# Two-layer trunk with recurrent, attention and convolution mixers and feed-forward layers

A Trainium2 kernel in Tile, and a series of changes to it. Each change is traced through the code, then its result is given.

The kernel keeps the activations in SBUF and runs `L` = 2 layers, each with three token mixers (a chunked recurrence in `thread_r`, latent attention in `thread_m`, a 31-tap convolution in `thread_c`), an output projection and a dense or expert feed-forward part. The mixers are Python generators, and `drive` takes one step of one generator at a time, so their instructions are traced interleaved, each thread at its own saved priority. When a step yields a view, `drive` also issues two matmuls on it at a priority offset of `WOFF`, into the scratch bank `wb`, to keep TensorE busy. Most weights arrive by DMA through `wtile`, are split into high and low float32r parts, and are multiplied with three matmuls in `mm3`. PSUM is shared out by tags with one or two slots each, and Tile orders all engines from each tile's access history and from the release of each slot.

## The inputs

The reference program's inputs, by name, type and shape:

~~~text
x: float32 [1, 256, 1024]
c: float32 [1, 1024]
positions: int32 [1, 256]
ada_w: float32 [1024, 6144]
ada_b: float32 [6144]
ada_layer_bias: float32 [2, 6144]
norm1_g: float32 [2, 1024]
norm2_g: float32 [2, 1024]
w_in: float32 [2, 1024, 1952]
w_out: float32 [2, 1024, 1024]
conv_w: float32 [2, 31, 256]
conv_b: float32 [2, 256]
conv_ln_g: float32 [2, 256]
conv_ln_b: float32 [2, 256]
mla_q_norm_g: float32 [2, 256]
mla_w_uq: float32 [2, 256, 768]
mla_kv_norm_g: float32 [2, 128]
mla_w_ukv: float32 [2, 128, 1024]
qk_norm_q: float32 [2, 96]
qk_norm_k: float32 [2, 96]
rwkv_mu: float32 [2, 1024]
rwkv_w0: float32 [2, 256]
rwkv_w_up: float32 [2, 64, 256]
rwkv_a0: float32 [2, 256]
rwkv_a_up: float32 [2, 64, 256]
rwkv_g_up: float32 [2, 128, 256]
rwkv_k_k: float32 [2, 256]
rwkv_k_a: float32 [2, 256]
rwkv_r_k: float32 [2, 4, 64]
rwkv_ln_g: float32 [2, 256]
rwkv_ln_b: float32 [2, 256]
ffn_w_gate: float32 [1, 1024, 2816]
ffn_w_up: float32 [1, 1024, 2816]
ffn_w_down: float32 [1, 2816, 1024]
moe_router: float32 [1, 1024, 8]
moe_w_gate: float32 [1, 8, 1024, 3584]
moe_w_up: float32 [1, 8, 1024, 3584]
moe_w_down: float32 [1, 8, 3584, 1024]
~~~

## The kernel

This version passes the check below. Parts that the changes do not touch are left out, as marked.

~~~python
import math
from contextlib import ExitStack
import concourse.bass as bass
import concourse.tile as tile
from concourse import mybir
from concourse._compat import with_exitstack
F32 = mybir.dt.float32
F32R = mybir.dt.float32r
BF16 = mybir.dt.bfloat16
I32 = mybir.dt.int32
AF = mybir.ActivationFunctionType
OP = mybir.AluOpType
AX = mybir.AxisListType
PSUM = bass.MemoryType.PSUM
P = 128
T = 256
D = 1024
KD = 8
L = 2
NE = 8
FF = 2816
NFF = FF // 256
MFF = 3584
NG = MFF // 512
RMS_EPS = 1e-6
LN_EPS = 1e-5
GN_EPS = 64e-5
CK = 31
RING = 3
CONV_V = (13, 13)
DEPTH_H = 3
WARM = 2
WOFF = 100000
EXTRA = 5
ADA_P = 3
ADA_B = 2
WSPLIT = 2
SCHED = (((0, 1.0, 0), (6, 1.6, 0), (6, 2.0, 0), (0, 1.6, 0)), ((0, 1.0, 0), (6, 1.6, 0), (6, 2.0, 0), (0, 1.6, 0)))
DEC = math.exp(-0.5)
MID = 63
_VEC = [("cw", 62), ("cb", 2), ("clg", 2), ("clb", 2),
# ... lines 42 to 47 left out
NV = _o
_CST = [("mA", 256), ("mcum", 129), ("lev", 160), ("id32", 32), ("hones", 2), ("ifr", 16)]
_CSM = [("iota", 128), ("mlo", 64), ("mhi", 64)]
# ... lines 51 to 54 left out
NC_ = _o
NCM = 256
RN = ("lo", "kT", "rT", "vT")
@with_exitstack
def trunk(ctx: ExitStack, tc: tile.TileContext, A, out, dbg=None, stop=None, soff=0):
    nc = tc.nc
    V, S, G, PE = nc.vector, nc.scalar, nc.gpsimd, nc.tensor
    cst = ctx.enter_context(tc.tile_pool(name="cst", bufs=1))
    big = ctx.enter_context(tc.tile_pool(name="big", bufs=1))
    spl = ctx.enter_context(tc.tile_pool(name="spl", bufs=3))
    sm = ctx.enter_context(tc.tile_pool(name="sm", bufs=2))
    dr = ctx.enter_context(tc.tile_pool(name="dr", bufs=1, space=bass.MemoryType.DRAM))
    ring = ctx.enter_context(tc.tile_pool(name="ring", bufs=RING))
    ps = ctx.enter_context(tc.tile_pool(name="ps", bufs=1, space=PSUM))
    PB = {"mm": 2, "at": 2, "r0": 1, "r1": 1, "pt": 1, "cv": 1}
    FREE4 = ("r0", "r1", "pt", "cv")
    rot = [0]
    def bank(tag, shape, name):
        if tag is None:
            tag = FREE4[rot[0] % 4]
            rot[0] += 1
        return ps.tile(shape, F32, tag=tag, name=name, bufs=PB[tag])
    def dump(name, ap):
        if dbg and name in dbg:
            nc.sync.dma_start(dbg[name], ap)
    extra = [None, 0]
    wcnt = [0]
    def wtile(src, n):
        i = wcnt[0] % (RING + extra[1])
        wcnt[0] += 1
        pool = ring if i < RING else extra[0]
        w = pool.tile([P, 2048], F32, tag="w", name="w", bufs=RING if i < RING else extra[1])
        nc.sync.dma_start(w[:, :n], src)
        return w
    def set_extra(pool, n):
        extra[0], extra[1] = pool, n
        wcnt[0] = 0
    def phase_pool(name):
        return tc.tile_pool(name=name, bufs=1, side="right", reuse_waits="tile")
    cB = big.tile([P, D], F32, tag="cB", name="cB")
    nc.sync.dma_start(cB, A["c"].to_broadcast([P, D]))
    x = big.tile([P, 2, D], F32, tag="x", name="x")
    idt = cst.tile([P, P], F32, name="idt")
    vec = cst.tile([P, L, NV], F32, name="vec")
    adab = cst.tile([P, 48], F32, name="adab")
    hold = []
    posi = cst.tile([P, 2], I32, name="posi")
    router = cst.tile([P, KD, NE], F32, name="router")
# ... lines 103 to 106 left out
    def load_consts():
        cs = big.tile([P, D], F32, tag="cs", name="cs")
        hold.append(cs)
        nc.sync.dma_start(cs[:, :NC_], A["cst"])
        cf = sm.tile([P, T], F32, tag="F", name="cf")
        nc.sync.dma_start(cf[:, :P], A["caus"])
        V.tensor_copy(causb, cf[:, :P])
        nc.sync.dma_start(posi, A["pos"])
        nc.sync.dma_start(router, A["router"])
    def C(n):
        o, w = CO[n]
        return hold[0][:, o:o + w]
    def vc(l, n, j=0, w=1):
        return vec[:, l, VO[n][0] + j:VO[n][0] + j + w]
    ident = idt
    mhalf = cst.tile([P, 32], F32, name="mhalf")
    G.memset(mhalf, -0.5)
    ones = cst.tile([P, P], F32, name="ones")
    G.memset(ones, 1.0)
    o256 = cst.tile([P, P], F32, name="o256")
    G.memset(o256, 1.0 / 256.0)
    identb = cst.tile([P, P], BF16, name="identb")
    V.tensor_copy(identb, ident)
    causb = cst.tile([P, P], BF16, name="causb")
    half = cst.tile([P, L, 6], F32, name="half")
    omu = cst.tile([P, L, 8], F32, name="omu")
    nkk = cst.tile([P, L, 2], F32, name="nkk")
    nka = cst.tile([P, L, 2], F32, name="nka")
    oka = cst.tile([P, L, 2], F32, name="oka")
    gq = cst.tile([P, L, 2], F32, name="gq")
# ... lines 137 to 145 left out
    def powmh(out_, in_, n):
        G.tensor_tensor(out_, in_, mhalf[:in_.shape[0], :n], OP.pow)
    cond = cst.tile([P, 48], F32, name="cond")
    mod = cst.tile([P, L, 48], F32, name="mod")
    bias = cst.tile([P, L, 48], F32, name="bias")
    g32 = cst.tile([P, L, 16], F32, name="g32")
# ... lines 152 to 156 left out
    silu = big.tile([P, D], F32, tag="gate", name="silu")
# ... lines 158 to 161 left out
    def cond_tile(w, j, every):
        acnt[0] += 1
        if every and acnt[0] % every == 0:
            for hf in range(2):
                c_ = slice(hf * 512, (hf + 1) * 512)
                G.tensor_tensor(w[:, c_], w[:, c_], cB[:, c_], OP.mult)
            S.activation(w, w, AF.Copy, accum_out=cond[:, j:j + 1])
        else:
            V.scalar_tensor_tensor(w, w, 1.0, cB, OP.mult, OP.mult, accum_out=cond[:, j:j + 1])
    def mods(l, a, b):
        V.tensor_tensor(mod[:, l, a:b], cond[:, a:b], bias[:, l, a:b], OP.add)
        for i, j in ((0, 8), (1, 32)):
            if a <= j < b:
                V.tensor_tensor(mod[:, l, j:j + 8], mod[:, l, j:j + 8], g32[:, l, 8 * i:8 * i + 8], OP.mult)
    def ada_rest(mx):
        for j in range(16, 48):
            w = mx.tile([P, D], F32, tag="adw", name="adw", bufs=ADA_B)
            nc.sync.dma_start(w, A["ada"][j])
            cond_tile(w, j, ADA_P)
            if j % 8 == 7:
                mods(0, j - 7, j + 1)
            yield
        mods(1, 0, 48)
    def gate_row(l, a, tag):
        t_ = big.tile([P, D], F32, tag=tag, name="g" + tag)
        for hf in range(2):
            pb = bank("cv", [P, 4, P], "pgate")
            for k in range(4):
                j = a + 4 * hf + k
                PE.matmul(pb[:, k], mod[:, l, j:j + 1].to_broadcast([P, P]), ident, start=True, stop=True)
            S.copy(t_[:, hf * 512:(hf + 1) * 512], pb.rearrange("p a b -> p (a b)"))
        return t_
    ang = cst.tile([P, 2, 16], F32, name="ang")
    cosT = cst.tile([P, 2, 16], F32, name="cosT")
    sinT = cst.tile([P, 2, 16], F32, name="sinT")
    def rope_tables():
        posf = cst.tile([P, 2], F32, name="posf")
# ... lines 199 to 201 left out
        n = cst.tile([P, 2, 16], F32, name="rn")
        ni = cst.tile([P, 2, 16], I32, name="rni")
        nh = cst.tile([P, 2, 16], F32, name="rnh")
# ... lines 205 to 222 left out
        PI = 3.1415925
# ... lines 224 to 228 left out
    def splitw(src, n=1024, shape=None, eng=None, pool=None):
        pool = pool or spl
        wh = pool.tile([P, 1024], F32R, tag="wh", name="wh", bufs=3)
        wl = pool.tile([P, 1024], F32R, tag="wl", name="wl", bufs=3)
        h = wh[:, :n]
        lo = wl[:, :n]
        if shape is not None:
            h = h.rearrange("p (a b) -> p a b", a=shape[0])
            lo = lo.rearrange("p (a b) -> p a b", a=shape[0])
        S.copy(h, src)
        (eng or V).tensor_tensor(lo, src, h.bitcast(F32), OP.subtract)
        return h, lo
    def mm3(o, aH, aL, bH, bL, start, stop):
        PE.matmul(o, aH, bH, start=start, stop=False)
        PE.matmul(o, aH, bL, start=False, stop=False)
        PE.matmul(o, aL, bH, start=False, stop=stop)
    def squares(xn, ss, t, hf):
        c_ = slice(hf * 512, (hf + 1) * 512)
        S.activation(xn[:, t, c_], x[:, t, c_], AF.Square, accum_out=ss[:, t, hf:hf + 1])
    def norm_front(xn, ss):
        rs = sm.tile([P, 2], F32, tag="rs", name="rs")
# ... lines 250 to 262 left out
    def modulate(out_, in_, l, a, k, act=False):
        g, sh = mod[:, l, a + 8 + k:a + 9 + k], mod[:, l, a + k:a + k + 1]
        if act or k % 2:
            S.activation(out_, in_, AF.Identity, scale=g, bias=sh)
        else:
            V.tensor_scalar(out_, in_, g, sh, OP.mult, OP.add)
    def norm_k(xT, l, a, k, hH, hL, act=False):
        F = sm.tile([P, T], F32, tag="F", name="F")
        modulate(F, xT[k // 2][:, k % 2], l, a, k, act)
        S.copy(hH[:, k], F)
        V.tensor_tensor(hL[:, k], F, hH[:, k].bitcast(F32), OP.subtract)
    def new_xn():
        return big.tile([P, 2, D], F32, tag="xn", name="xn"), sm.tile([P, 2, 2], F32, tag="ss", name="ss")
    def new_h():
        return (big.tile([P, KD, T], F32R, tag="hH", name="hH"), big.tile([P, KD, T], F32R, tag="hL", name="hL"))
    wsc = [0]
    def wsel():
        wsc[0] += 1
        return G if WSPLIT and wsc[0] % WSPLIT == 0 else V
    def proj256(w, hH, hL, name):
        w = w.rearrange("p (k c) -> p k c", k=KD)
        pu = bank("mm", [P, 2, T], name)
        for h in range(2):
            WH, WL = splitw(w[:, :, h * P:(h + 1) * P], 1024, (KD, P), wsel())
            for k in range(KD):
                mm3(pu[:, h], WH[:, k], WL[:, k], hH[:, k], hL[:, k], k == 0, k == KD - 1)
        return pu
    def rproj(l, xT, hH, hL, mx):
        puR = [bank(tg, [P, 2, T], "puR") for tg in ("mm", "mm", "at", "at")]
        wr = None
        if l == 0:
            w2 = mx.tile([P, 4, D], F32, tag="MT", name="w2")
        def stage(j):
# ... lines 296 to 299 left out
            elif i < 6:
                w = mx.tile([P, D], F32, tag="adw", name="adw", bufs=ADA_B)
            else:
                tg = ("smA", "cs")[i - 6]
                w = big.tile([P, D], F32, tag=tg, name=tg)
            nc.sync.dma_start(w, A["ada"][j])
            cond_tile(w, j, 0)
        for k in range(KD):
# ... lines 308 to 315 left out
            WH, WL = splitw(wr[:, (k % 2) * D:(k % 2 + 1) * D], eng=G if l == 0 else wsel())
# ... lines 317 to 325 left out
    def mixers(l, hH, hL, puR, mx):
# ... lines 327 to 329 left out
        def rbank(shape, name):
            rr[0] += 1
            return bank(("r0", "r1")[rr[0] % 2], shape, name)
        def thread_r():
            smA = big.tile([P, D], F32, tag="smA", name="smA")
            nc.sync.dma_start(smA, A["smA"][l])
            lbB = mx.tile([P, T], F32, tag="lbB", name="lbB")
            nc.sync.dma_start(lbB, A["lnb"][l:l + 1].to_broadcast([P, T]))
            u = {}
            for nm, i, pu in zip(RN, (3, 1, 0, 2), puR):
                ut = mx.tile([P, 2, T], F32, tag=nm, name=nm)
# ... lines 341 to 349 left out
            tw = mx.tile([P, T], F32, tag="tw", name="tw")
# ... lines 351 to 355 left out
            th1 = mx.tile([P, 2, T], F32, tag="th1", name="th1")
# ... lines 357 to 360 left out
            na = mx.tile([P, 2, T], F32, tag="na", name="na")
# ... lines 362 to 366 left out
            kkn = mx.tile([P, 2, T], F32, tag="kkn", name="kkn")
            sq = mx.tile([P, 2, T], F32, tag="sq", name="sq")
# ... lines 369 to 376 left out
            rs = mx.tile([P, 8], F32, tag="krs", name="krs")
            V.tensor_scalar(rs, psS[:, :8], 1e-24, None, OP.max)
            powmh(rs, rs, 8)
            rsx = mx.tile([P, 8, 64], F32, tag="rsx", name="rsx")
# ... lines 381 to 383 left out
            for c in range(2):
                for j in range(2):
                    o = (c * 2 + j) * 2
                    PE.matmul(rkB[:, j, c * P:(c + 1) * P], rsx[:, o:o + 2].rearrange("p a b -> p (a b)"), ident,
                              start=True, stop=True)
            V.tensor_tensor(kkn, kkn, rkB, OP.mult)
            yield kkn[:, 0]
            EE = mx.tile([P, 2, 2, 2, 129], F32, tag="EE", name="EE")
            Ep = EE[:, 0]
            En = EE[:, 1]
            for j in range(2):
                pc = rbank([P, 2, 129], "pc")
                for c in range(2):
                    PE.matmul(pc[:, c], th1[:, c, j * P:(j + 1) * P], C("mcum"), start=True, stop=True)
                S.activation(Ep[:, j], pc, AF.Exp)
                S.activation(En[:, j], pc, AF.Exp, scale=-1.0)
            def c4(t_):
                return t_.rearrange("p j (c t) -> p j c t", c=2)
            yield Ep[:, 1, 0]
            AR = mx.tile([P, 2, 2, 2, P], F32, tag="AR", name="AR")
            yield
            bt = mx.tile([P, 2, T], F32, tag="bt", name="bt")
            kt = mx.tile([P, 2, T], F32, tag="kt", name="kt")
            kp = mx.tile([P, 2, T], F32, tag="rsx", name="kp")
            for j in range(2):
                V.tensor_tensor(AR[:, j, :, 0], c4(kkn)[:, j], Ep[:, j, :, 0:128], OP.mult)
                G.tensor_tensor(AR[:, j, :, 1], c4(rT)[:, j], Ep[:, j, :, 1:129], OP.mult)
                V.tensor_scalar(kp[:, j], na[:, j], nka[:, l, j:j + 1], oka[:, l, j:j + 1], OP.mult, OP.add)
            V.tensor_tensor(bt, kkn, na, OP.mult)
            V.tensor_tensor(kp, kp, kT, OP.mult)
            for j in range(2):
                V.tensor_tensor(c4(bt)[:, j], c4(bt)[:, j], En[:, j, :, 1:129], OP.mult)
                V.tensor_tensor(c4(kt)[:, j], c4(kp)[:, j], En[:, j, :, 1:129], OP.mult)
            Dd = mx.tile([P, 2], F32, tag="Dd", name="Dd")
            for j in range(2):
                G.tensor_tensor(Dd[:, j:j + 1], Ep[:, j, 0, 128:129], En[:, j, 1, 0:1], OP.mult)
            yield bt[:, 0]
            vtok = mx.tile([P, 2, T], F32, tag="th1", name="vtok")
            pv = rbank([P, 2, T], "pv")
            for c in range(2):
                for j in range(2):
                    PE.transpose(pv[:, c, j * P:(j + 1) * P], vT[:, j, c * P:(c + 1) * P], ident)
            S.copy(vtok, pv)
            yield vtok[:, 0]
            bktok = mx.tile([P, 2, T], F32, tag="vT", name="bktok")
            pb = rbank([P, 2, T], "pb")
            for i, src in enumerate((bt, kt)):
                for j in range(2):
                    PE.transpose(pb[:, i, j * P:(j + 1) * P], src[:, j, 0:P], ident)
            S.copy(bktok, pb)
            MT = mx.tile([P, 8, 4, P], F32, tag="MT", name="MT")
            G.memset(MT[64:128, :, :, 0:64], 0.0)
            Rf = mx.tile([P, 1032], F32, tag="EE", name="Rf")[:, :1024].rearrange("p (h t) -> p h t", h=8)
            G.memset(Rf, 0.0)
            T64 = mx.tile([P, 8, 64], F32, tag="kkn", name="T64")[0:64]
            G.memset(T64, 0.0)
            yt = mx.tile([P, 2, T], F32, tag="kT", name="yt")
            S0 = mx.tile([P, 2, 2, 64], F32, tag="S0", name="S0")
            G.memset(S0, 0.0)
            yield bktok[:, 0]
            bon = mx.tile([P, 2, T], F32, tag="sq", name="bon")
# ... lines 445 to 451 left out
            bsum = mx.tile([P, 8], F32, tag="bsum", name="bsum")
            S.copy(bsum, psB[:, :8])
            yield bon[:, 0]
            sg = mx.tile([P, T], F32, tag="tw", name="sg")
# ... lines 456 to 460 left out
            gt = mx.tile([P, 2, T], F32, tag="lo", name="gt")
            S.copy(gt, psG)
            Pm = mx.tile([P, 2, T], F32, tag="na", name="Pm")
            Qm = mx.tile([P, 2, T], F32, tag="rT", name="Qm")
# ... lines 465 to 470 left out
            def h4(t_):
                return t_.rearrange("p (h i) -> p h i", h=4)
            for c in range(2):
                for h in range(4):
                    j, s = divmod(h, 2)
                    hc = c * 4 + h
                    r0 = 64 * s
                    pa = rbank([P, 4, P], "pA")
                    arhs = AR[r0:r0 + 64, j, c].rearrange("p a t -> p (a t)")
                    PE.matmul(pa[:, 0:2].rearrange("p a t -> p (a t)"), bt[r0:r0 + 64, j, c * P:(c + 1) * P], arhs, start=True, stop=True)
                    PE.matmul(pa[:, 2:4].rearrange("p a t -> p (a t)"), kt[r0:r0 + 64, j, c * P:(c + 1) * P], arhs, start=True, stop=True)
                    for a_, b_ in ((0, 0), (64, 64)):
                        V.tensor_tensor(MT[a_:a_ + 64, hc, :, b_:].rearrange("p (x y) t -> p x y t", x=2),
                                        pa[a_:a_ + 64, :, b_:].rearrange("p (x y) t -> p x y t", x=2),
                                        mA[a_:a_ + 64, :, b_:].unsqueeze(1).to_broadcast([64, 2, 2, P - b_]), OP.mult)
                    yield MT[:, hc, 1]
            yield
            fl = "p h t -> p (h t)"
            hss = [slice(c * 4, c * 4 + 4) for c in range(2)]
            rt = ("r0", "r1")
            q32 = [slice(32 * i, 32 * i + 32) for i in range(4)]
            NTl, Rr, Tt, Xx = [], [], [], []
            for c in range(2):
                NT = mx.tile([P, 4, 32], F32, tag=f"NT{c}", name="NT")
                for i in range(4):
                    (S.copy if i % 2 else V.tensor_copy)(NT[q32[i]], MT[q32[i], hss[c], 0, q32[i]])
                nl = mx.tile([P, 5, 4, 32], F32, tag=f"NTl{c}", name="NTl")
                V.tensor_tensor(nl, NT.unsqueeze(1).to_broadcast([P, 5, 4, 32]), lev.unsqueeze(2).to_broadcast([P, 5, 4, 32]), OP.mult)
                R = mx.tile([P, 4, 32], F32, tag=f"R{c}", name="R")
                t_ = mx.tile([P, 4, 32], F32, tag=f"T{c}", name="Tt")
# ... lines 501 to 505 left out
                Xx.append(mx.tile([P, 4, 64], F32, tag=f"X{c}", name="X")[:, :, 0:32])
            for lv in range(1, 5):
                pxy = []
                for c in range(2):
                    pxy.append(bank(rt[c], [P, 2, 4, 32], "pxy"))
                    for i in range(4):
                        for h in range(4):
                            PE.matmul(pxy[c][q32[i], 0, h], NTl[c][q32[i], lv, h], Tt[c][q32[i], h], start=True, stop=True)
                    S.copy(Xx[c], pxy[c][:, 0])
                    yield Tt[c].rearrange(fl)
                for c in range(2):
                    for i in range(4):
                        for h in range(4):
                            PE.matmul(pxy[c][q32[i], 1, h], Rr[c][q32[i], h], Xx[c][q32[i], h], start=True, stop=True)
                    V.tensor_tensor(Tt[c], Tt[c], pxy[c][:, 1], OP.add)
                    V.transpose(Rr[c].rearrange(fl), Tt[c].rearrange(fl))
                    yield Tt[c].rearrange(fl)
            yield
            pz = [bank(rt[c], [P, 4, 4, 32], "pz") for c in range(2)]
            X2, X3 = [], []
            for c in range(2):
                x2 = mx.tile([P, 4, 64], F32, tag=f"X{c}", name="X2")[:, :, 0:32]
# ... lines 528 to 538 left out
            for c in range(2):
# ... lines 540 to 545 left out
                for b in range(2):
                    S.copy(Rf[q32[2 * b], hss[c], q32[2 * b + 1]], pz[c][q32[2 * b], 1])
            yield Rf[:, 0]
            pz = [bank(rt[c], [P, 2, 4, 64], "pz2") for c in range(2)]
            for c in range(2):
                for h in range(4):
                    PE.matmul(pz[c][64:128, 0, h], MT[0:64, c * 4 + h, 0, 64:128], T64[:, c * 4 + h], start=True, stop=True)
                x3 = mx.tile([P, 4, 64], F32, tag=f"X{c}", name="X3")
                X3.append(x3)
                S.copy(x3[64:128], pz[c][64:128, 0])
            for c in range(2):
                for h in range(4):
                    PE.matmul(pz[c][0:64, 1, h], X3[c][64:128, h], Rf[64:128, c * 4 + h, 64:128], start=True, stop=True)
                V.tensor_copy(Rf[0:64, hss[c], 64:128], pz[c][0:64, 1])
            yield Rf[:, 0]
            WU = [mx.tile([P, 2, 4, 64], F32, tag=("bt", "kt")[c], name="WU") for c in range(2)]
            pwu = [bank(rt[c], [P, 2, 4, 64], "pwu") for c in range(2)]
            for c in range(2):
                for h in range(4):
                    PE.matmul(pwu[c][:, 0, h], MT[:, c * 4 + h, 2], vtok[:, c, h * 64:(h + 1) * 64],
                              start=(c == 0 or h == 0), stop=(c == 0))
                if c == 0:
                    V.tensor_copy(WU[0][:, 0], pwu[0][:, 0])
                    for h in range(4):
                        PE.matmul(pwu[0][:, 1, h], Rf[:, h], WU[0][:, 0, h], start=True, stop=True)
                    V.tensor_copy(WU[0][:, 1], pwu[0][:, 1])
            yield WU[0][:, 0].rearrange("p h i -> p (h i)")
            pS = bank("r0", [P, 2, 64], "pS")
            for h in range(4):
                j, s = divmod(h, 2)
                r = slice(64 * s, 64 * s + 64)
                PE.matmul(pS[r, j], bktok[:, 1, h * 64:(h + 1) * 64], vtok[:, 0, h * 64:(h + 1) * 64], start=True, stop=False)
                PE.matmul(pS[r, j], bktok[:, 0, h * 64:(h + 1) * 64], WU[0][:, 1, h], start=False, stop=True)
            for j in range(2):
                for s in range(2):
# ... lines 581 to 585 left out
            yield WU[0][:, 1].rearrange("p h i -> p (h i)")
            V.tensor_copy(WU[1][:, 0], pwu[1][:, 0])
            for h in range(4):
                PE.matmul(pwu[1][:, 1, h], Rf[:, 4 + h], WU[1][:, 0, h], start=True, stop=True)
            V.tensor_copy(WU[1][:, 1], pwu[1][:, 1])
            for c in range(2):
                py = bank(rt[c], [P, 4, 64], "py")
# ... lines 593 to 598 left out
                for h in range(4):
                    PE.matmul(py[:, h], MT[:, c * 4 + h, 1], WU[c][:, 1, h], start=False, stop=(h == 3))
                y4 = h4(yt[:, c])
                st = sm.tile([P, 8], F32, tag="st", name="st")
                V.tensor_reduce(st[:, 0:4], py, AX.X, OP.add)
                V.tensor_scalar(st[:, 0:4], st[:, 0:4], -1.0 / 64, None, OP.mult)
                V.tensor_tensor(y4, py, st[:, 0:4].unsqueeze(2).to_broadcast([P, 4, 64]), OP.add)
                ysq = mx.tile([P, 2, T], F32, tag="rsx", name="ysq")[:, 0].rearrange("p (h i) -> p h i", h=4)
                yield y4.rearrange("p h i -> p (h i)")
                S.activation(ysq, y4, AF.Square)
                V.tensor_reduce(st[:, 4:8], ysq, AX.X, OP.add)
                V.tensor_scalar(st[:, 4:8], st[:, 4:8], 1.0 / 64, GN_EPS, OP.mult, OP.add)
                powmh(st[:, 4:8], st[:, 4:8], 4)
                V.tensor_tensor(y4, y4, st[:, 4:8].unsqueeze(2).to_broadcast([P, 4, 64]), OP.mult)
                V.tensor_tensor(yt[:, c], yt[:, c], Pm[:, c], OP.mult)
                V.tensor_tensor(yt[:, c], yt[:, c], Qm[:, c], OP.add)
                yield yt[:, c]
            dump(f"yr{l}", yt)
            res["yt"] = yt
        def thread_m():
            wq = wtile(A["win"][l, 0], 2048)
# ... lines 620 to 622 left out
            cq = mx.tile([P, 3, T], F32, tag="cq", name="cq")
            csq = mx.tile([P, 2, 8, 96], F32, tag="q", name="csq").rearrange("p t h d -> p (t h d)")[:, :768].rearrange("p (a t) -> p a t", a=3)
# ... lines 625 to 628 left out
            rst = mx.tile([P, 4], F32, tag="rst", name="rst")
# ... lines 630 to 635 left out
            yield cq[:, 0]
            w2 = wkv[:, :1280].rearrange("p (k c) -> p k c", k=KD)
            pu = bank("mm", [P, 2, T], "pukv")
            WH, WL = splitw(w2[:, :, 0:P], 1024, (KD, P))
            for k in range(KD):
                mm3(pu[:, 0], WH[:, k], WL[:, k], hH[:, k], hL[:, k], k == 0, k == KD - 1)
            WH, WL = splitw(w2[:, :, P:P + 32], 256, (KD, 32))
# ... lines 643 to 646 left out
            krT = sm.tile([P, T], F32, tag="F", name="krT")
            S.copy(krT[0:32], pu[0:32, 1])
            kr0 = mx.tile([P, 2, 32], F32, tag="kr0", name="kr0")
            pst = bank("pt", [P, 512], "pst")
            for t in range(2):
                PE.transpose(pst[:, 32 + 32 * t:64 + 32 * t], krT[0:32, t * P:(t + 1) * P], ident[0:32, 0:32])
            S.copy(kr0, pst[:, 32:96].rearrange("p (t d) -> p t d", t=2))
            for t in range(2):
# ... lines 655 to 657 left out
            yield cq[:, 2]
            krr = mx.tile([P, 2, 32], F32, tag="krr", name="krr")
            tb = mx.tile([P, 2, 2, 4, 16], F32, tag="tb", name="tb")
            for i in range(2):
                g1 = vc(l, "gr", 32 * i, 16).unsqueeze(1).to_broadcast([P, 2, 16])
                g2 = vc(l, "gr", 32 * i + 16, 16).unsqueeze(1).to_broadcast([P, 2, 16])
                G.tensor_tensor(tb[:, i, :, 0], cosT, g1, OP.mult)
                G.tensor_tensor(tb[:, i, :, 1], sinT, g2, OP.mult)
                G.tensor_tensor(tb[:, i, :, 2], sinT, g1, OP.mult)
                G.tensor_tensor(tb[:, i, :, 3], cosT, g2, OP.mult)
            r12 = mx.tile([P, 3, 8, 32], F32, tag="kf", name="r12")
            r1 = r12[:, 0]
            r2 = r12[:, 1]
            def rope(dst, src, tbl, shape, a, b):
                bc = lambda m: tbl[:, m].unsqueeze(1).to_broadcast([P, shape, 16])
                V.tensor_tensor(a[:, :, 0:16], src[:, :, 0:16], bc(0), OP.mult)
                V.tensor_tensor(b[:, :, 0:16], src[:, :, 16:32], bc(1), OP.mult)
                V.tensor_tensor(a[:, :, 16:32], src[:, :, 0:16], bc(2), OP.mult)
                V.tensor_tensor(b[:, :, 16:32], src[:, :, 16:32], bc(3), OP.mult)
                V.tensor_tensor(dst[:, :, 0:16], a[:, :, 0:16], b[:, :, 0:16], OP.subtract)
                V.tensor_tensor(dst[:, :, 16:32], a[:, :, 16:32], b[:, :, 16:32], OP.add)
# ... lines 679 to 681 left out
            q = mx.tile([P, 2, 8, 96], F32, tag="q", name="q")
            isc = 96.0 ** -0.5
            s8 = mx.tile([P, 2, 2, 8], F32, tag="s8", name="s8")
            kv = big.tile([P, 2, 8, P], F32, tag="xn", name="kv")
            for t in range(2):
                for hf in range(2):
                    pq = bank("at", [P, 512], "pq")
                    for k in range(2):
                        PE.matmul(pq[:, :384], cq[:, k, t * P:(t + 1) * P], smB[:, k * 768 + hf * 384:k * 768 + (hf + 1) * 384],
                                  start=(k == 0), stop=(k == 1))
                    S.activation(q[:, t, hf * 4:(hf + 1) * 4].rearrange("p h d -> p (h d)"), pq[:, :384], AF.Copy, scale=rst[:, t:t + 1])
                    pk = bank("at", [P, 512], "pk")
                    PE.matmul(pk, cq[:, 2, t * P:(t + 1) * P], smC[:, hf * 512:(hf + 1) * 512], start=True, stop=True)
                    S.activation(kv[:, t, hf * 4:(hf + 1) * 4].rearrange("p h d -> p (h d)"), pk, AF.Copy, scale=rst[:, 2 + t:3 + t])
                    yield q[:, t, hf * 4:(hf + 1) * 4].rearrange("p h d -> p (h d)")
                j1 = mx.tile([P, 8, 96], F32, tag="ot", name="j1")
# ... lines 698 to 700 left out
                j2 = mx.tile([P, 8, 96], F32, tag="ot", name="j2")
                S.activation(j2[:, :, 0:64], kv[:, t, :, 0:64], AF.Square)
                S.activation(j2[:, :, 64:96], kr0[:, t].unsqueeze(1).to_broadcast([P, 8, 32]), AF.Square)
                V.tensor_reduce(s8[:, 1, t], j2, AX.X, OP.add)
                V.tensor_scalar(s8[:, :, t], s8[:, :, t], 1.0 / 96, RMS_EPS, OP.mult, OP.add)
                G.tensor_tensor(s8[:, :, t], s8[:, :, t], mhalf[:, 0:16].rearrange("p (a h) -> p a h", a=2), OP.pow)
                V.tensor_scalar(s8[:, 0, t], s8[:, 0, t], isc, None, OP.mult)
                yield kv[:, t, 0]
            ot = mx.tile([P, 2, 512], F32, tag="ot", name="ot")
            qk = {}
            def head_a(h):
                if h % 4 == 0:
                    kf = mx.tile([P, 2, 4, 96], F32, tag="kf", name="kf")
                    qk["kf"] = kf
                    for t in range(2):
                        r_ = s8[:, 1, t, h:h + 4]
                        V.tensor_tensor(kf[:, t, :, 0:64], kv[:, t, h:h + 4, 0:64], r_.unsqueeze(2).to_broadcast([P, 4, 64]), OP.mult)
                        V.tensor_tensor(kf[:, t, :, 64:96], krr[:, t:t + 1].to_broadcast([P, 4, 32]), r_.unsqueeze(2).to_broadcast([P, 4, 32]), OP.mult)
                qkT = mx.tile([96, 2, T], F32, tag="qkT", name="qkT", bufs=2)
                pt = bank("mm", [P, 2, T], "ptq")
                for i, (src, hh) in enumerate(((q, h), (qk["kf"], h % 4))):
                    for t in range(2):
                        PE.transpose(pt[:96, i, t * P:(t + 1) * P], src[:, t, hh], ident)
                S.activation(qkT[:, 0], pt[:96, 0], AF.Copy, scale=gq[:96, l, 0:1])
                (V.tensor_scalar(qkT[:, 1], pt[:96, 1], gq[:96, l, 1:2], None, OP.mult) if h % 2 else
                 S.activation(qkT[:, 1], pt[:96, 1], AF.Copy, scale=gq[:96, l, 1:2]))
                psc = bank("at", [P, 512], "psc")
                PE.matmul(psc[:, 0:128], qkT[:, 0, 0:P], qkT[:, 1, 0:P], start=True, stop=False)
                PE.matmul(psc[:, 0:128], identb, causb, start=False, stop=True)
                PE.matmul(psc[:, 128:384], qkT[:, 0, P:T], qkT[:, 1], start=True, stop=False)
                PE.matmul(psc[:, 256:384], identb, causb, start=False, stop=True)
                mxx = sm.tile([P, 4], F32, tag="mxx", name="mxx", bufs=4)
                V.tensor_reduce(mxx[:, 0:1], psc[:, 0:128], AX.X, OP.max)
                V.tensor_reduce(mxx[:, 1:2], psc[:, 128:384], AX.X, OP.max)
                V.scalar_tensor_tensor(mxx[:, 0:2], mxx[:, 0:2], -1.0, s8[:, 0, :, h], OP.mult, OP.mult)
                pe = sm.tile([P, 384], F32, tag="pe", name="pe", bufs=3)
                S.activation(pe[:, 0:128], psc[:, 0:128], AF.Exp, scale=s8[:, 0, 0, h:h + 1], bias=mxx[:, 0:1], accum_out=mxx[:, 2:3])
                S.activation(pe[:, 128:384], psc[:, 128:384], AF.Exp, scale=s8[:, 0, 1, h:h + 1], bias=mxx[:, 1:2], accum_out=mxx[:, 3:4])
                V.reciprocal(mxx[:, 2:4], mxx[:, 2:4])
                return psc, pe, mxx
            def head_b(h, psc, pe, mxx):
                ppt = bank("pt", [P, 4, P], "ppt")
                for b in range(3):
                    PE.transpose(ppt[:, b], pe[:, b * P:(b + 1) * P], ident)
                pT = sm.tile([P, 384], F32, tag="pT", name="pT").rearrange("p (b t) -> p b t", b=3)
                (S.copy if h % 2 else V.tensor_copy)(pT, ppt[:, 0:3])
                po = ppt[:, 3].rearrange("p (t d) -> p t d", t=2)
                PE.matmul(po[:, 0], pT[:, 0], kv[:, 0, h, 64:128], start=True, stop=True)
                PE.matmul(po[:, 1], pT[:, 1], kv[:, 0, h, 64:128], start=True, stop=False)
                PE.matmul(po[:, 1], pT[:, 2], kv[:, 1, h, 64:128], start=False, stop=True)
                for t in range(2):
                    S.activation(ot[:, t, h * 64:(h + 1) * 64], po[:, t], AF.Copy, scale=mxx[:, 2 + t:3 + t])
            hq = []
            for h in range(8):
                hq.append((h, *head_a(h)))
                yield hq[-1][2]
                if len(hq) == DEPTH_H:
                    head_b(*hq.pop(0))
                    yield
            for a_ in hq:
                head_b(*a_)
                yield
            dump(f"ot{l}", ot)
            res["ot"] = ot
        def thread_c():
            wa = wtile(A["win"][l, 1], 2048)
            wg = wtile(A["win"][l, 2], 2048)
            ca = mx.tile([P, 2, 2, T], F32, tag="cacc", name="ca")[:, 0]
            yield
            z = mx.tile([P, 2, 30 + T], F32, tag="z", name="z")
# ... lines 771 to 777 left out
            cacc = mx.tile([P, 2, 2, T], F32, tag="cacc", name="cacc")
# ... lines 779 to 782 left out
            for kk in range(1, CK):
                for j in range(2):
# ... lines 785 to 787 left out
                    elif kk > CONV_V[l]:
                        cp = sm.tile([P, T], F32, tag="F", name="cp")
# ... lines 790 to 797 left out
            yc = cacc[:, 0]
            ysq = cacc[:, 1]
            pm = bank("pt", [P, 512], "pm")
            for j in range(2):
                PE.matmul(pm[:, :T], o256, yc[:, j], start=(j == 0), stop=(j == 1))
            for j in range(2):
                V.tensor_tensor(yc[:, j], yc[:, j], pm[:, :T], OP.subtract)
                S.activation(ysq[:, j], yc[:, j], AF.Square)
            yield
            pvv = bank("pt", [P, 512], "pvv")
            for t in range(2):
                for j in range(2):
                    PE.matmul(pvv[:, t:t + 1], ysq[:, j, t * P:(t + 1) * P], o256[:, 0:1], start=(j == 0), stop=(j == 1))
            crs = mx.tile([P, 2], F32, tag="crs", name="crs")
            V.tensor_scalar(crs, pvv[:, 0:2], LN_EPS, None, OP.add)
            powmh(crs, crs, 2)
            pm2 = bank("pt", [P, 512], "pm2")
            for t in range(2):
                PE.matmul(pm2[:, t * P:(t + 1) * P], crs[:, t:t + 1].to_broadcast([P, P]), ident, start=True, stop=True)
            for j in range(2):
                V.tensor_tensor(yc[:, j], yc[:, j], pm2[:, :T], OP.mult)
                S.activation(ysq[:, j], yc[:, j], AF.Tanh, scale=half[:, l, j:j + 1], bias=half[:, l, 2 + j:3 + j])
                S.activation(yc[:, j], yc[:, j], AF.Identity, scale=half[:, l, j:j + 1], bias=half[:, l, 2 + j:3 + j])
                V.scalar_tensor_tensor(yc[:, j], ysq[:, j], 1.0, yc[:, j], OP.add, OP.mult)
# ... lines 822 to 824 left out
        def background():
            if l == 0:
                yield from ada_rest(mx)
        wb = bank("cv", [P, 512], "wb")
        def drive(threads):
            p0 = tc.cur_priority
            live = [[g, a, float(n), 0, p0 + b] for g, a, n, b in threads]
            while live:
                th = min(live, key=lambda t_: t_[1] + t_[3] * t_[2])
                th[3] += 1
                tc.cur_priority = th[4]
                try:
                    ap = next(th[0])
                    th[4] = tc.cur_priority
                    if ap is not None and WARM:
                        tc.cur_priority += WOFF
                        for _ in range(WARM):
                            PE.matmul(wb[:, 0:P], ident, ap[:, 0:P], start=True, stop=True)
                except StopIteration:
                    live.remove(th)
            tc.cur_priority = p0 + 60000
        drive([(f(), a, n, b) for f, a, n, b in ((thread_r, *SCHED[l][0]), (thread_m, *SCHED[l][1]), (thread_c, *SCHED[l][2]), (background, *SCHED[l][3]))])
        yt, ot, yc = res["yt"], res["ot"], res["yc"]
        mixH = big.tile([P, KD, T], F32R, tag="hH", name="mixH")
        mixL = big.tile([P, KD, T], F32R, tag="hL", name="mixL")
# ... lines 850 to 876 left out
    def accs():
        return [[bank(tg, [P, 512], "acc") for _ in range(2)] for tg in ("mm", "at")]
    def outproj(l, mixH, mixL, gb, sq):
        acc = accs()
        w = None
        def mm(k, t, WH, WL):
            ts_ = slice(t * P, (t + 1) * P)
            for hf in range(2):
                cs_ = slice(hf * 512, (hf + 1) * 512)
                mm3(acc[t][hf], mixH[:, k, ts_], mixL[:, k, ts_], WH[:, cs_], WL[:, cs_], k == 0, k == KD - 1)
        last = []
        for k in range(KD):
            if k % 2 == 0:
                w = wtile(A["wout"][l, k // 2], 2048)
            W = splitw(w[:, (k % 2) * D:(k % 2 + 1) * D], eng=wsel())
# ... lines 892 to 900 left out
    def dense_ffn(hH, hL, gb, fp, sq):
        acc = accs()
        pend = None
        def down(p, last, ts=(0, 1), W=None):
            f, H, Lo, wd, kk = p
            WH, WL = W or splitw(wd[:, kk * D:(kk + 1) * D])
            for t in ts:
                ts_ = slice(t * P, (t + 1) * P)
                for hf in range(2):
                    cs_ = slice(hf * 512, (hf + 1) * 512)
                    mm3(acc[t][hf], H[:, ts_], Lo[:, ts_], WH[:, cs_], WL[:, cs_], f == 0, last)
        for i in range(NFF):
# ... lines 913 to 915 left out
            for kk in range(2):
                f = 2 * i + kk
                pgu = bank(None, [P, 2, T], "pgu")
                for a, w in ((0, wg), (1, wu)):
                    WH, WL = splitw(w[:, :, kk * P:(kk + 1) * P], 1024, (KD, P))
                    for k in range(KD):
                        mm3(pgu[:, a], WH[:, k], WL[:, k], hH[:, k], hL[:, k], k == 0, k == KD - 1)
                sgt = fp.tile([P, T], F32, tag="sgt", name="sgt", bufs=2)
                S.activation(sgt, pgu[:, 0], AF.Silu)
                V.tensor_tensor(sgt, sgt, pgu[:, 1], OP.mult)
                H = fp.tile([P, T], F32R, tag="h1H", name="h1H", bufs=2)
                Lo = fp.tile([P, T], F32R, tag="h1L", name="h1L", bufs=2)
# ... lines 928 to 933 left out
        W = [splitw(p[3][:, p[4] * D:(p[4] + 1) * D]) for p in pend]
# ... lines 935 to 938 left out
    def moe(hF, xn, gb, mp, pl):
        mA = C("mA").rearrange("p (f t) -> p f t", f=2)
        csm = mp.tile([P, NCM], F32, tag="csm", name="csm")
        nc.scalar.dma_start(csm, A["csm"])
        iota = csm[:, 0:P]
        pr = mp.tile([P, 2, NE], F32, tag="pr", name="pr")
        lm = mp.tile([P, 2, 4], F32, tag="lm", name="lm")
# ... lines 946 to 952 left out
        a = mp.tile([P, 2, NE, NE], F32, tag="ra", name="ra")
        b = mp.tile([P, 2, NE, NE], F32, tag="rb", name="rb")
        mlo = csm[:, 128:192].rearrange("p (e f) -> p e f", e=NE)
        mhi = csm[:, 192:256].rearrange("p (e f) -> p e f", e=NE)
        sel = mp.tile([P, 2, NE], F32, tag="sel", name="sel")
# ... lines 958 to 967 left out
        wgt = mp.tile([P, 2, NE], F32, tag="wgt", name="wgt")
# ... lines 969 to 977 left out
        slot = mp.tile([P, 2, NE], F32, tag="slot", name="slot")
# ... lines 979 to 986 left out
        cmx = mp.tile([P, 1], F32, tag="cmx", name="cmx")
        cmi = mp.tile([P, 1], I32, tag="cmi", name="cmi")
# ... lines 989 to 991 left out
        def overflow(fp):
            for e in range(NE):
                s2 = fp.tile([P, 2], F32, tag="s2", name="s2")
                oh = fp.tile([P, 2, P], F32, tag="oh2", name="oh2")
# ... lines 996 to 998 left out
                xg = fp.tile([P, KD, P], F32, tag="xg", name="xg")
# ... lines 1000 to 1004 left out
                ohT = fp.tile([P, 2, P], F32, tag="ohT2", name="ohT2")
# ... lines 1006 to 1012 left out
                for g in range(NG):
                    pgu = [bank("mm", [P, 512], "pG2"), bank("at", [P, 512], "pU2")]
                    for pp_, nm in zip(pgu, ("mg", "mu")):
                        for hf in range(2):
                            w = fp.tile([P, 2048], F32, tag="fw", name="fw", bufs=3)
# ... lines 1018 to 1021 left out
                    h1 = fp.tile([P, 512], F32, tag="h12", name="h12")
# ... lines 1023 to 1027 left out
                    hT = fp.tile([P, 4, P], F32, tag="hT2", name="hT2")
                    V.tensor_copy(hT, pt)
                    for q2 in range(2):
                        w = fp.tile([P, 2048], F32, tag="fw", name="fw", bufs=3)
# ... lines 1032 to 1037 left out
                for hf in range(2):
                    cs_ = slice(hf * 512, (hf + 1) * 512)
                    yy = fp.tile([P, 512], F32, tag="h12", name="yy")
# ... lines 1041 to 1052 left out
        def nextw(nm, e, g, hf):
            key, w = pre.pop(0) if pre else (order.pop(0), None)
            assert key == (nm, e, g, hf)
            return w if w is not None else wtile(A[nm][e, g, hf], 2048)
# ... lines 1057 to 1059 left out
        with tc.If(cnt > P - soff):
            with tc.tile_pool(name="ovf", bufs=1) as fp:
                overflow(fp)
        with tc.tile_pool(name="mp2", bufs=1) as mp2:
            experts(mp2, xn, gb, slot, wgt, iota, nextw)
    def experts(mp, xn, gb, slot, wgt, iota, nextw):
        def gather(e):
            oh = mp.tile([P, 2, P], F32, tag="oh", name="oh", bufs=2)
            for t in range(2):
                V.tensor_scalar(oh[:, t], iota, slot[:, t, e:e + 1], None, OP.is_equal)
            if e % 2:
                xH = big.tile([P, KD, P], F32R, tag="smA", name="xH")
                xL = big.tile([P, KD, P], F32R, tag="gate", name="xL")
            else:
                xHL = big.tile([P, 2, KD, P], F32R, tag="hH", name="xHL")
                xH, xL = xHL[:, 0], xHL[:, 1]
            for k4 in range(2):
# ... lines 1077 to 1082 left out
                gF = mp.tile([P, 4, P], F32, tag="gF", name="gF")
# ... lines 1084 to 1092 left out
            ohT = mp.tile([P, 2, P], F32R, tag="ohT", name="ohT", bufs=2)
            V.tensor_copy(ohT, po[:, 0:256].rearrange("p (t s) -> p t s", t=2))
            sw = mp.tile([P, 1], F32, tag="sw", name="sw", bufs=2)
            V.tensor_copy(sw, po[:, 256:257])
            return xH, xL, ohT, sw
        def combine(e, y, ohT, sw):
            yHL = big.tile([P, 2, D], F32R, tag="hL", name="yHL")
            yH, yL = yHL[:, 0], yHL[:, 1]
            for hf in range(2):
                cs_ = slice(hf * 512, (hf + 1) * 512)
                ys = mp.tile([P, 512], F32, tag="ys", name="ys", bufs=2)
# ... lines 1104 to 1116 left out
        def msplit(src):
            mc[0] += 1
            return splitw(src, 1024, None, G if mc[0] % 4 == 0 else V, (spl, mp)[mc[0] % 2])
# ... lines 1120 to 1122 left out
        def gateup(e, g):
# ... lines 1124 to 1126 left out
            for pp_, nm in ((pG, "mg"), (pU, "mu")):
                for hf in range(2):
                    w = nextw(nm, e, g, hf)
                    for q2 in range(2):
                        WH, WL = msplit(w[:, q2 * 1024:(q2 + 1) * 1024])
# ... lines 1132 to 1135 left out
            h1 = mp.tile([P, 512], F32, tag="h1", name="h1", bufs=2)
# ... lines 1137 to 1139 left out
        def down(e, g, h1):
# ... lines 1141 to 1144 left out
            H = mp.tile([P, 4, P], F32R, tag="mH", name="mH", bufs=2)
            Lo = mp.tile([P, 4, P], F32R, tag="mL", name="mL", bufs=2)
# ... lines 1147 to 1151 left out
            for i in range(4):
                w = wds[i // 2]
                WH, WL = msplit(w[:, (i % 2) * D:(i % 2 + 1) * D])
# ... lines 1155 to 1173 left out
    for l in range(L):
# ... lines 1175 to 1184 left out
        with phase_pool(f"ph{l}") as ph:
# ... lines 1186 to 1200 left out
            else:
                hF = big.tile([P, KD, T], F32, tag="hH", name="hF")
# ... lines 1203 to 1214 left out
    def put(n, a):
        o, w = CO[n]
        c[:, o:o + w] = np.asarray(a, f).reshape(P, w)
# ... lines 1218 to 1228 left out
def _consts_moe():
    import numpy as np
    p, e = np.arange(P), np.arange(NE)
    iota = np.broadcast_to(p[None, :], (P, P))
    lo = np.broadcast_to((e[None, :] < e[:, None]).reshape(1, NE * NE), (P, NE * NE))
    hi = np.broadcast_to((e[None, :] > e[:, None]).reshape(1, NE * NE), (P, NE * NE))
    return np.concatenate([iota, lo, hi], 1).astype(np.float32)
def _causal():
    import numpy as np
    p = np.arange(P)
    return np.where(p[None, :] <= p[:, None], 0.0, -1e30).astype(np.float32)
# ... lines 1240 to 1244 left out
    def cm(a):
        return a.reshape(-1, P).T
# ... lines 1247 to 1259 left out
        def put(n, a):
            o, w = VO[n]
            vec[l, :a.shape[0], o:o + w] = a
# ... lines 1263 to 1307 left out
def kernel(**inputs):
# ... lines 1309 to 1312 left out
    args = {n: nc.dram_tensor(n, a.shape, mybir.dt.from_np(a.dtype), kind="ExternalInput").ap() for n, a in arrays.items()}
    out = nc.dram_tensor("out", (T, D), F32, kind="ExternalOutput").ap()
# ... lines 1315 to 1319 left out
~~~

## The check

Each version is built for the chip and then run in the instruction-level simulator with its race detector on. The run must end, and the outputs must be finite and agree with the reference within bounds. A version can fail by a data race (a PSUM bank conflict among them), a semaphore race, a deadlock, NaN or inf, wrong values, a read of memory that it has not written, or a refusal by the build. The simulator fills memory that was never written with NaN and refuses most reads of bytes that still belong to an earlier tile. Tile gives a tile its slot at its first write; tiles of one tag take their slots in the order in which the code first writes them, while other ready work may be reordered; a deadlock over slots is found when the kernel is built.

## Change 1, to the kernel above

~~~diff
--- before.py
+++ after.py
@@ -693,7 +693,7 @@
                     pk = bank("at", [P, 512], "pk")
                     PE.matmul(pk, cq[:, 2, t * P:(t + 1) * P], smC[:, hf * 512:(hf + 1) * 512], start=True, stop=True)
                     S.activation(kv[:, t, hf * 4:(hf + 1) * 4].rearrange("p h d -> p (h d)"), pk, AF.Copy, scale=rst[:, 2 + t:3 + t])
-                    yield q[:, t, hf * 4:(hf + 1) * 4].rearrange("p h d -> p (h d)")
+                    yield
                 j1 = mx.tile([P, 8, 96], F32, tag="ot", name="j1")
                 S.activation(j1, q[:, t], AF.Square)
                 V.tensor_reduce(s8[:, 0, t], j1, AX.X, OP.add)
@@ -705,7 +705,7 @@
                 V.tensor_scalar(s8[:, :, t], s8[:, :, t], 1.0 / 96, RMS_EPS, OP.mult, OP.add)
                 G.tensor_tensor(s8[:, :, t], s8[:, :, t], mhalf[:, 0:16].rearrange("p (a h) -> p a h", a=2), OP.pow)
                 V.tensor_scalar(s8[:, 0, t], s8[:, 0, t], isc, None, OP.mult)
-                yield kv[:, t, 0]
+                yield
             ot = mx.tile([P, 2, 512], F32, tag="ot", name="ot")
             qk = {}
             def head_a(h):
@@ -753,7 +753,7 @@
             hq = []
             for h in range(8):
                 hq.append((h, *head_a(h)))
-                yield hq[-1][2]
+                yield
                 if len(hq) == DEPTH_H:
                     head_b(*hq.pop(0))
                     yield
@@ -797,21 +797,21 @@
             yield
             yc = cacc[:, 0]
             ysq = cacc[:, 1]
-            pm = bank("pt", [P, 512], "pm")
+            pm = bank("cv", [P, 512], "pm")
             for j in range(2):
                 PE.matmul(pm[:, :T], o256, yc[:, j], start=(j == 0), stop=(j == 1))
             for j in range(2):
                 V.tensor_tensor(yc[:, j], yc[:, j], pm[:, :T], OP.subtract)
                 S.activation(ysq[:, j], yc[:, j], AF.Square)
             yield
-            pvv = bank("pt", [P, 512], "pvv")
+            pvv = bank("cv", [P, 512], "pvv")
             for t in range(2):
                 for j in range(2):
                     PE.matmul(pvv[:, t:t + 1], ysq[:, j, t * P:(t + 1) * P], o256[:, 0:1], start=(j == 0), stop=(j == 1))
             crs = mx.tile([P, 2], F32, tag="crs", name="crs")
             V.tensor_scalar(crs, pvv[:, 0:2], LN_EPS, None, OP.add)
             powmh(crs, crs, 2)
-            pm2 = bank("pt", [P, 512], "pm2")
+            pm2 = bank("cv", [P, 512], "pm2")
             for t in range(2):
                 PE.matmul(pm2[:, t * P:(t + 1) * P], crs[:, t:t + 1].to_broadcast([P, P]), ident, start=True, stop=True)
             for j in range(2):
@@ -825,7 +825,6 @@
         def background():
             if l == 0:
                 yield from ada_rest(mx)
-        wb = bank("cv", [P, 512], "wb")
         def drive(threads):
             p0 = tc.cur_priority
             live = [[g, a, float(n), 0, p0 + b] for g, a, n, b in threads]
@@ -834,12 +833,8 @@
                 th[3] += 1
                 tc.cur_priority = th[4]
                 try:
-                    ap = next(th[0])
+                    next(th[0])
                     th[4] = tc.cur_priority
-                    if ap is not None and WARM:
-                        tc.cur_priority += WOFF
-                        for _ in range(WARM):
-                            PE.matmul(wb[:, 0:P], ident, ap[:, 0:P], start=True, stop=True)
                 except StopIteration:
                     live.remove(th)
             tc.cur_priority = p0 + 60000
~~~

The change drops `drive`'s warm matmuls and their bank `wb`, makes several of `thread_m`'s yields bare, and moves `pm`, `pvv` and `pm2` from tag "pt" to tag "cv". Two things are to be checked: whether the single "cv" slot is free of any earlier live tile when `pm`, `pvv` and `pm2` are each first written, and whether nothing besides `drive` needs `wb` or the yielded views.

`PB` gives "cv" one slot. Earlier takers such as `pgate` in `gate_row` end with their own reader, the `S.copy` into `t_`. `pm` is last read by the two subtracts into `yc[:, j]`, and `pvv`'s matmuls read `ysq`, which is the Square of those results. `pvv` is last read by `V.tensor_scalar(crs, pvv[:, 0:2], LN_EPS, None, OP.add)`, and `pm2`'s matmuls read `crs`. The first `pvv` matmul needs only the Square of j == 0, but a tile's release covers all its accessors, so it waits for both subtracts; `pm2` waits through `crs` by data as well. No reader of an earlier tile needs a later one. One slot serves the three in turn, with no circle.

A yielded view is received by `next(th[0])` and by nothing else. Each view used to feed two matmuls with `start=True, stop=True` into the same 128 columns of `wb`, so every product wiped the one before it and no sum was carried. `th[4]` was saved ahead of `tc.cur_priority += WOFF`, so each thread resumes at the priority it had. The tiles behind the views lose these extra readers and keep their real ones.

Verdict: it passes the check.

Result: the version passed the check.

## Change 2, to the kernel above

~~~diff
--- before.py
+++ after.py
@@ -604,7 +604,7 @@
                 V.tensor_scalar(st[:, 0:4], st[:, 0:4], -1.0 / 64, None, OP.mult)
                 V.tensor_tensor(y4, py, st[:, 0:4].unsqueeze(2).to_broadcast([P, 4, 64]), OP.add)
                 ysq = mx.tile([P, 2, T], F32, tag="rsx", name="ysq")[:, 0].rearrange("p (h i) -> p h i", h=4)
-                yield y4.rearrange("p h i -> p (h i)")
+                yield ysq.rearrange("p h i -> p (h i)")
                 S.activation(ysq, y4, AF.Square)
                 V.tensor_reduce(st[:, 4:8], ysq, AX.X, OP.add)
                 V.tensor_scalar(st[:, 4:8], st[:, 4:8], 1.0 / 64, GN_EPS, OP.mult, OP.add)
@@ -693,7 +693,7 @@
                     pk = bank("at", [P, 512], "pk")
                     PE.matmul(pk, cq[:, 2, t * P:(t + 1) * P], smC[:, hf * 512:(hf + 1) * 512], start=True, stop=True)
                     S.activation(kv[:, t, hf * 4:(hf + 1) * 4].rearrange("p h d -> p (h d)"), pk, AF.Copy, scale=rst[:, 2 + t:3 + t])
-                    yield q[:, t, hf * 4:(hf + 1) * 4].rearrange("p h d -> p (h d)")
+                    yield
                 j1 = mx.tile([P, 8, 96], F32, tag="ot", name="j1")
                 S.activation(j1, q[:, t], AF.Square)
                 V.tensor_reduce(s8[:, 0, t], j1, AX.X, OP.add)
@@ -705,7 +705,7 @@
                 V.tensor_scalar(s8[:, :, t], s8[:, :, t], 1.0 / 96, RMS_EPS, OP.mult, OP.add)
                 G.tensor_tensor(s8[:, :, t], s8[:, :, t], mhalf[:, 0:16].rearrange("p (a h) -> p a h", a=2), OP.pow)
                 V.tensor_scalar(s8[:, 0, t], s8[:, 0, t], isc, None, OP.mult)
-                yield kv[:, t, 0]
+                yield
             ot = mx.tile([P, 2, 512], F32, tag="ot", name="ot")
             qk = {}
             def head_a(h):
@@ -753,7 +753,7 @@
             hq = []
             for h in range(8):
                 hq.append((h, *head_a(h)))
-                yield hq[-1][2]
+                yield
                 if len(hq) == DEPTH_H:
                     head_b(*hq.pop(0))
                     yield
@@ -797,7 +797,7 @@
             yield
             yc = cacc[:, 0]
             ysq = cacc[:, 1]
-            pm = bank("pt", [P, 512], "pm")
+            pm = bank("cv", [P, 512], "pm")
             for j in range(2):
                 PE.matmul(pm[:, :T], o256, yc[:, j], start=(j == 0), stop=(j == 1))
             for j in range(2):
~~~

The change yields `ysq` instead of `y4` in `thread_r`, makes three of `thread_m`'s yields bare, and moves `pm` from tag "pt" to tag "cv". Two things are to be checked: whether `wb` gives up the single "cv" slot before `pm` is first written and is not written again afterwards, and whether `ysq` has been written when `drive`'s warm matmuls read it.

`PB["cv"]` is 1, so `wb` and `pm` share one bank. The accessors of `wb` are the warm matmuls in `drive`, and its release depends on every one of them. The first write of `pm`, the `o256` matmul with `start=(j == 0)`, is ordered after that release and overwrites the columns that `pm` uses. No write to `wb` falls inside the life of `pm`.

`ysq = mx.tile([P, 2, T], F32, tag="rsx", name="ysq")` stands directly before the yield, and its first write, `S.activation(ysq, y4, AF.Square)`, directly after it. On receiving the view, `drive` issues `WARM` = 2 matmuls on `ap[:, 0:P]`; the Square is traced only at the thread's following `next`. At c == 0 the read therefore has no write before it in the history of `ysq`, and the Square can only be ordered behind the read. The "rsx" bytes still belong to `kp`, the tag's preceding tile, so the simulator refuses the read. On a chip the stale values would reach only the scratch `wb`, and no output would change.

Verdict: it reads memory that it has not written, or goes out of bounds.

Result: the version read memory that it had not written, or went out of bounds.

~~~text
RuntimeError: Attempt to read data for sbuf tensor ysq_2124 (id: 265) accessed memory that's potentially conflicting with
  - kp_900 (line 407, id: 132)
~~~

## Change 3, to the kernel above

~~~diff
--- before.py
+++ after.py
@@ -604,7 +604,7 @@
                 V.tensor_scalar(st[:, 0:4], st[:, 0:4], -1.0 / 64, None, OP.mult)
                 V.tensor_tensor(y4, py, st[:, 0:4].unsqueeze(2).to_broadcast([P, 4, 64]), OP.add)
                 ysq = mx.tile([P, 2, T], F32, tag="rsx", name="ysq")[:, 0].rearrange("p (h i) -> p h i", h=4)
-                yield y4.rearrange("p h i -> p (h i)")
+                yield ysq.rearrange("p h i -> p (h i)")
                 S.activation(ysq, y4, AF.Square)
                 V.tensor_reduce(st[:, 4:8], ysq, AX.X, OP.add)
                 V.tensor_scalar(st[:, 4:8], st[:, 4:8], 1.0 / 64, GN_EPS, OP.mult, OP.add)
~~~

The change makes `thread_r` yield `ysq` instead of `y4` just before the Square activation, so `drive`'s warm matmuls take `ysq` as their moving operand. Two things are to be checked: whether `ysq` has been written at the point where those matmuls read it, and whether `ysq` owns the "rsx" slot by then, with the tag's earlier tile released.

In `thread_r` the tile call `ysq = mx.tile([P, 2, T], F32, tag="rsx", name="ysq")` emits no write. The yield is the next line, and `S.activation(ysq, y4, AF.Square)` is the one after. `drive` receives the view from `next(th[0])` and issues `WARM` = 2 matmuls with `ap[:, 0:P]` as moving operand, 128 of the 256 columns, before the generator is resumed. At c == 0 the read enters the access history ahead of any write, so there is no write for it to wait on, and the Square is held behind the read. The operand is unwritten.

The tag "rsx" is used by `rsx`, then `kp`, then `ysq`, each 512 fp32 or 2048 bytes per partition. A tile takes its slot at its first write, which for `ysq` is the Square. At the matmul the bytes are still those of `kp`, and the simulator refuses the read. The `ysq` of c == 1 repeats the fault, but c == 0 is traced first. On a chip only the scratch `wb` would take the stale values.

Verdict: it reads memory that it has not written, or goes out of bounds.

Result: the version read memory that it had not written, or went out of bounds.

~~~text
RuntimeError: Attempt to read data for sbuf tensor ysq_2152 (id: 265) accessed memory that's potentially conflicting with
  - kp_900 (line 407, id: 132)
~~~

## Change 4, to the kernel above

~~~diff
--- before.py
+++ after.py
@@ -545,7 +545,7 @@
                 V.tensor_copy(T64[32:64, hss[c], 0:32], pz[c][32:64, 2])
                 for b in range(2):
                     S.copy(Rf[q32[2 * b], hss[c], q32[2 * b + 1]], pz[c][q32[2 * b], 1])
-            yield Rf[:, 0]
+            yield
             pz = [bank(rt[c], [P, 2, 4, 64], "pz2") for c in range(2)]
             for c in range(2):
                 for h in range(4):
@@ -557,7 +557,7 @@
                 for h in range(4):
                     PE.matmul(pz[c][0:64, 1, h], X3[c][64:128, h], Rf[64:128, c * 4 + h, 64:128], start=True, stop=True)
                 V.tensor_copy(Rf[0:64, hss[c], 64:128], pz[c][0:64, 1])
-            yield Rf[:, 0]
+            yield
             WU = [mx.tile([P, 2, 4, 64], F32, tag=("bt", "kt")[c], name="WU") for c in range(2)]
             pwu = [bank(rt[c], [P, 2, 4, 64], "pwu") for c in range(2)]
             for c in range(2):
@@ -569,7 +569,7 @@
                     for h in range(4):
                         PE.matmul(pwu[0][:, 1, h], Rf[:, h], WU[0][:, 0, h], start=True, stop=True)
                     V.tensor_copy(WU[0][:, 1], pwu[0][:, 1])
-            yield WU[0][:, 0].rearrange("p h i -> p (h i)")
+            yield
             pS = bank("r0", [P, 2, 64], "pS")
             for h in range(4):
                 j, s = divmod(h, 2)
@@ -583,7 +583,7 @@
             for j in range(2):
                 PE.matmul(pwu[1][:, 0, 2 * j:2 * j + 2].rearrange("p h i -> p (h i)"), AR[:, j, 1, 0],
                           S0[:, j].rearrange("p s i -> p (s i)"), start=False, stop=(j == 1))
-            yield WU[0][:, 1].rearrange("p h i -> p (h i)")
+            yield
             V.tensor_copy(WU[1][:, 0], pwu[1][:, 0])
             for h in range(4):
                 PE.matmul(pwu[1][:, 1, h], Rf[:, 4 + h], WU[1][:, 0, h], start=True, stop=True)
~~~

The change makes four of `thread_r`'s yields bare, so `drive` issues no warm matmuls on `Rf` and on both halves of `WU[0]`. Two things are to be checked: whether the `pz`, `pwu` and `pS` banks on "r0" and "r1" still pass on in order without those matmuls, and whether every real read of `Rf` and `WU[0]` still follows its write.

"r0" and "r1" have one slot each, while the dropped matmuls wrote `wb` on "cv". The second `pz[c]` is last read by `S.copy(x3[64:128], pz[c][64:128, 0])` and `V.tensor_copy(Rf[0:64, hss[c], 64:128], pz[c][0:64, 1])`, and its release lets `pwu[c]` in. `pwu[0]` is last read by the copy into `WU[0][:, 1]`, and its release, which covers that copy, lets `pS` into "r0". `pwu[1]` stays open on "r1" meanwhile. The Trainium skill's page "PSUM — Partial Sum Buffer" says a first matmul clears bits only in its own bank, so warm matmuls had no part in that group.

`Rf` is written by `G.memset`, the `S.copy` blocks and the `V.tensor_copy` above, all traced before `PE.matmul(pwu[0][:, 1, h], Rf[:, h], WU[0][:, 0, h], start=True, stop=True)`. That matmul also follows the copy into `WU[0][:, 0]`, and the reads of `WU[0][:, 1]` for `pS` and `py` follow its copy. These are write-to-read edges from the access history, and each stands without the scratch reads.

Verdict: it passes the check.

Result: the version passed the check.
